# A change to a kernel

A Trainium2 kernel in Tile. Each change is traced through the code before it is run; then its result is given, and at the end why.

## The inputs

From the reference program:

~~~python
D_MODEL = 1024
BATCH = 1
SEQ = 256
DEPTH = 1
MEM_LEN = 256
HEAD_DIM = 64
MIX_WIDTH = D_MODEL
DA_WIDTH = MIX_WIDTH // 2
SB_WIDTH = MIX_WIDTH - DA_WIDTH
DA_HEADS = DA_WIDTH // (2 * HEAD_DIM)
DA_V = 2 * HEAD_DIM
SB_HEADS = SB_WIDTH // HEAD_DIM
DA_Q_COLS = DA_HEADS * 2 * HEAD_DIM
DA_K_COLS = DA_HEADS * 2 * HEAD_DIM
DA_V_COLS = DA_HEADS * DA_V
SB_COLS = SB_HEADS * HEAD_DIM
IN_COLS = DA_Q_COLS + DA_K_COLS + DA_V_COLS + 3 * SB_COLS
ROT_DIM = HEAD_DIM // 4
ROPE_THETA = 500000.0
X_HEADS = 4
X_HEAD_DIM = D_MODEL // X_HEADS
D_FF = 4 * D_MODEL
Q_BLOCK = 128
EPS = 1e-6
ROPE_THETA_2 = 10000.0
NORM_EPS = 1e-6
NEG = -1e30
NSA_HEADS = 12
NSA_KV_GROUPS = 3
NSA_HPG = NSA_HEADS // NSA_KV_GROUPS
CMP_BLOCK = 32
CMP_STRIDE = 16
CMP_HIDDEN = 256
SLC_BLOCK = 64
SLC_TOPK = 16
WIN_SIZE = 512
SLC_Q_BLOCK = 64
WIN_Q_BLOCK = 128
DIL_PAIRS = ((128, 1), (512, 4), (2048, 16))
DIL_GROUPS = len(DIL_PAIRS)
DIL_HPG = 4
DIL_HEADS = DIL_GROUPS * DIL_HPG
def setup_inputs(seed=0):
    out = dict(first_inputs(seed))
    for name, value in second_inputs(seed + 1).items():
        if name != "x":
            out[name + "_2"] = value
    return out
def setup_inputs(seed=0):
    import zlib
    import numpy as np
    out = dict(_drawn_inputs(seed))
    spreads = {}
    factors = {'lambda_k1': 3.127,
     'lambda_q2': 3.306,
     'g_subln': 4.834,
     'g_cross': 8.0,
     'g_mem': 8.0,
     'g_mlp': 3.211,
     'norm1_g_2': 7.557,
     'q_norm_a_2': 8.0,
     'k_norm_cmp_2': 8.0,
     'k_norm_slc_2': 8.0,
     'k_norm_win_2': 8.0,
     'cmp_k_pos_2': 5.913,
     'q_norm_b_2': 8.0,
     'k_norm_b_2': 8.0,
     'norm2_g_2': 8.825,
     'cmp_v_pos_2': 6.064}
    for name, (base, spread) in spreads.items():
        noise = np.random.default_rng([zlib.crc32(name.encode()), seed]).standard_normal(out[name].shape)
        drawn = base * np.exp(spread * noise) if base else spread * noise
        out[name] = __import__('jax').numpy.asarray(drawn.astype(out[name].dtype))
    for name, factor in factors.items():
        out[name] = (out[name] * factor).astype(out[name].dtype)
    return out
~~~

## The kernel

This version passes the check below. Parts that the changes do not touch are left out, as marked.

~~~python
import math
from contextlib import ExitStack
import numpy as np
import concourse.bass as bass
import concourse.tile as tile
from concourse import mybir
F32 = mybir.dt.float32
F32R = mybir.dt.float32r
I32 = mybir.dt.int32
AF = mybir.ActivationFunctionType
ALU = mybir.AluOpType
AX = mybir.AxisListType
PSUM = bass.MemoryType.PSUM
P = 128
T = 256
NT = 2
D = 1024
KC = 8
HD = 64
# ... lines 20 to 26 left out
NSA_H = 12
NSA_G = 3
# ... lines 29 to 35 left out
def shape_constants():
# ... lines 37 to 42 left out
    for w, d in DIL:
        parts = []
        for qo, ko in ((P, P), (P, 0)):
            diff = (q + qo) - (k + ko)
            ok = (diff >= 0) & (diff <= w) & (diff % d == 0)
            parts.append(np.where(ok, 0.0, BIG).astype(np.float32))
        rows.append(np.concatenate(parts, 1))
    c["masks"] = np.stack(rows, 1)
# ... lines 51 to 54 left out
    c["cmpmask"] = np.stack([np.where(okc, 0.0, BIG), np.where(okc, 1.0, 0.0)], 1).astype(np.float32)
# ... lines 56 to 64 left out
    c["ropec"] = np.tile(cs(cc), (NSA_G, 1, 1))
    c["inv1"] = np.power(np.float32(500000.0), -np.arange(0, 16, 2, dtype=np.float32) / np.float32(16)).astype(
        np.float32)[None, :]
    c["headsel"] = (np.arange(64)[:, None] // 16 == np.arange(4)[None, :]).astype(np.float32)
    return c
def two_pi_pieces():
    rest, out = 2 * math.pi, []
    for _ in range(4):
        e = math.floor(math.log2(rest)) - 6
        p = math.floor(rest / 2.0 ** e) * 2.0 ** e
        out.append(p)
# ... lines 76 to 82 stand in the diff
    def __init__(self, *gens):
        self.gens, self.debt = list(gens), 0.0
    def fill(self, us):
        self.debt += us
        while self.debt > 0 and self.gens:
            try:
                self.debt -= next(self.gens[0])
            except StopIteration:
                self.gens.pop(0)
        if not self.gens:
            self.debt = 0.0
    def flush(self):
        self.fill(1e9)
# ... lines 96 to 98 left out
class Builder:
    def __init__(self, ctx, tc, I, O):
        self.tc, self.nc, self.I, self.O = tc, tc.nc, I, O
# ... lines 102 to 105 left out
        self.ps = tp("psum", 1, space=PSUM)
# ... lines 107 to 120 left out
    def t(self, shape, tag, bufs=None, dt=F32, pool=None):
        self.n += 1
        name = f"{tag}_{self.n}"
        if bufs is None:
            n = int(np.prod(shape[1:]))
            _, tag, bufs = next(c for c in self.CLASSES if c[0] >= n)
        return (pool or self.sp).tile(list(shape), dt, name=name, tag=tag, bufs=bufs)
    def G(self, shape=(P, 512)):
        return self.t(shape, "G", 3, pool=self.ps)
    def Z(self, shape=(P, 512)):
        return self.t(shape, "Z", 2, pool=self.ps)
    def X(self, shape=(P, 512)):
        return self.t(shape, "X", 2, pool=self.ps)
    def Oo(self, shape=(P, 512)):
        return self.t(shape, "O", 1, pool=self.ps)
    def const(self, name, shape, dt=F32, src=None, temp=None):
        t = self.t(shape, temp, self.NP if temp == "p" else None) if temp else self.cp.tile(
# ... lines 138 to 140 left out
    NRAW, NPART, NP = 2, 9, 10
    def wunit(self, src, j, n, dmas=1):
        nc = self.nc
        raw = self.t([P, j, n], "wraw", self.NRAW, pool=self.wp)
        for i in range(dmas):
            js = slice(i * j // dmas, (i + 1) * j // dmas)
# ... lines 147 to 149 left out
        for j0 in range(0, j, rows):
            for c0 in range(0, n, cols):
# ... lines 152 to 154 left out
                nc.scalar.activation(hi, r, AF.Copy)
# ... lines 156 to 161 left out
    def wcols_ahead(self, w, c0):
# ... lines 163 to 167 left out
        for j in range(0, KC, 2):
            self.split1(hi[:, j:j + 2], lo[:, j:j + 2], raw[:, j:j + 2])
# ... lines 170 to 174 left out
    def mm3(self, out, w, x, first, last):
        mm = self.nc.tensor.matmul
        mm(out, w[0], x[0], start=first, stop=False, skip_group_check=True)
        mm(out, w[0], x[1], start=False, stop=False, skip_group_check=True)
        mm(out, w[1], x[0], start=False, stop=last, skip_group_check=True)
# ... lines 180 to 185 left out
    def split(self, hi, lo, chunk, gain, ks):
        for k in ks:
            self.split1(hi[:, k], lo[:, k], chunk(k), None if gain is None else gain[:, k:k + 1])
    def split1(self, hi, lo, c, g=None, scale=None):
        nc = self.nc
        if g is None and scale is None:
            nc.scalar.activation(hi, c, AF.Copy)
            nc.vector.tensor_tensor(out=lo, in0=c, in1=hi, op=ALU.subtract)
        else:
            s = g if g is not None else scale
            nc.scalar.activation(hi, c, AF.Copy, scale=s)
            nc.vector.scalar_tensor_tensor(out=lo, in0=c, scalar=s, in1=hi, op0=ALU.mult, op1=ALU.subtract)
# ... lines 198 to 207 left out
    def gemm_n(self, u, x, n, outs, where=None):
# ... lines 209 to 214 left out
        mm = self.nc.tensor.matmul
        for k in range(KC):
            w = u(k)
            for tt in range(NT):
                ts_ = slice(tt * P, (tt + 1) * P)
                first = k == 0 and (tt == 0 or 2 * n > 512)
                mm(outs[tt], x[0][:, k, ts_], w[0], start=first, stop=False, skip_group_check=True)
                mm(outs[tt], x[0][:, k, ts_], w[1], start=False, stop=False, skip_group_check=True)
                mm(outs[tt], x[1][:, k, ts_], w[0], start=False, stop=(k == KC - 1), skip_group_check=True)
            yield 0.00256 * n
    def acc_new(self):
        return [self.Z((P, 2, T)), self.X((P, 2, T)), self.Z((P, 2, T)), self.X((P, 2, T))]
    def acc_add(self, acc, w, j, x, first, last, ms=range(KC)):
        for m in ms:
            self.mm3(acc[m // 2][:, m % 2], w(j, m * P, m * P + P), x, first=(first and m % 2 == 0), last=last)
    def sumsq(self, x, gain2=None, square=None, whole=False):
        nc = self.nc
        acc = self.t([P, T], "ss")
        acc2 = None if gain2 is None else self.t([P, 2, T], "ss2")
        for k in range(0, KC, 2):
            s = self.t([P, 2, T], "sq2")
            if gain2 is not None:
# ... lines 237 to 239 left out
                if k:
                    nc.vector.tensor_tensor(out=acc2, in0=acc2, in1=s2, op=ALU.add)
# ... lines 242 to 245 left out
            if k == 0:
                nc.gpsimd.tensor_tensor(out=acc, in0=s[:, 0], in1=s[:, 1], op=ALU.add)
            elif k < KC - 2 or whole:
                for j in range(2):
                    nc.gpsimd.tensor_tensor(out=acc, in0=acc, in1=s[:, j], op=ALU.add)
        accs = [acc] if whole else [acc, s[:, 0], s[:, 1]]
        return accs if gain2 is None else (accs, [acc2[:, 0], acc2[:, 1]])
    def rsqrt(self, out, in_, scale):
# ... lines 254 to 256 left out
        nc.vector.tensor_scalar(out=v, in0=in_, scalar1=scale, scalar2=EPS, op0=ALU.mult, op1=ALU.add)
# ... lines 258 to 261 left out
        nc.vector.scalar_tensor_tensor(out=out, in0=v, scalar=1.5, in1=y, op0=ALU.add, op1=ALU.mult)
    def rstd_n(self, accs, n, tag):
        ps = self.Oo()
        for i, parts in enumerate(accs):
            for tt in range(NT):
                for j, a in enumerate(parts):
# ... lines 268 to 281 left out
    def row(self, r, tag):
        ps = self.Oo()
# ... lines 284 to 289 left out
        self.nc.scalar.activation(out, ps[:, :T], AF.Copy)
        return out
    def rstd_t(self, acc, n, tag):
        ps = self.Oo()
# ... lines 294 to 297 left out
    def transpose(self, out, in_):
        n = in_.shape[0]
        self.nc.tensor.transpose(out, in_, self.ident[:n, :n])
    def setup(self):
        nc, I = self.nc, self.I
# ... lines 303 to 311 left out
        self.g = {n: gains[:, 8 * i:8 * i + 8] for i, n in enumerate(GAINS)}
# ... lines 313 to 315 left out
        self.one = self.cp.tile([P, 1], F32, name="one")
# ... lines 317 to 323 left out
    def setup2(self):
        self.tri = self.const("tri", [P, P])
        self.masks = self.const("masks", [P, 4, 256])
        self.rope1()
        self.lam()
    def rope1(self):
        nc = self.nc
        pos = self.const("pos", [P, NT], I32)
        inv = self.const("inv1", [P, 8], src=self.I["inv1"].to_broadcast([P, 8]))
# ... lines 333 to 339 left out
        nc.vector.tensor_scalar(out=n, in0=ang, scalar1=1.0 / (2 * math.pi), scalar2=magic, op0=ALU.mult, op1=ALU.add)
        nc.vector.tensor_scalar(out=n, in0=n, scalar1=-magic, scalar2=None, op0=ALU.add)
        for p in two_pi_pieces():
            nc.vector.scalar_tensor_tensor(out=ang, in0=n, scalar=-p, in1=ang, op0=ALU.mult, op1=ALU.add)
# ... lines 344 to 348 left out
        self.with_tables("trig_and_small", nc.scalar.activation(pin, ang, AF.Copy), [lambda: nc.scalar.activation(self.sin1, ang, AF.Sin),
                                                lambda: nc.scalar.activation(n, ang, AF.Sin, scale=0.5)])
        nc.vector.tensor_tensor(out=n, in0=n, in1=n, op=ALU.mult)
        nc.vector.tensor_scalar(out=self.cos1, in0=n, scalar1=-2.0, scalar2=1.0, op0=ALU.mult, op1=ALU.add)
    def lam(self):
        nc = self.nc
        v = self.const("lambdas", [P, 4, HD], src=self.I["lambdas"].to_broadcast([P, 4, HD]), temp="lv")
# ... lines 356 to 359 left out
        nc.vector.tensor_reduce(out=s, in_=p, axis=AX.X, op=ALU.add)
        nc.scalar.activation(s, s, AF.Exp)
        nc.vector.tensor_tensor(out=self.lamb, in0=s[:, 0:1], in1=s[:, 1:2], op=ALU.subtract)
        nc.vector.tensor_scalar(out=self.lamb, in0=self.lamb, scalar1=LAM_INIT, scalar2=None, op0=ALU.add)
    def sb_project(self, act, half, rr, res):
# ... lines 365 to 369 left out
        rb = r[:, None, :].to_broadcast([P, 2, T])
# ... lines 371 to 375 left out
        for tt in range(NT):
            nc.scalar.activation(v[:, tt], o[tt], AF.Copy, scale=rn[:, tt:tt + 1])
        res += [q, k, v]
    def sb_heads(self, q, k, v, ys, F):
        nc, mm = self.nc, self.nc.tensor.matmul
        heads = [(c, a, slice(64 * a, 64 * a + 64)) for c in range(2) for a in range(2)]
        e = self.t([P, 4, 384], "sbe")
        zs = []
        for i, (c, a, rs) in enumerate(heads):
            z = (self.Z, self.X)[i % 2]()
            zs.append(z)
            mm(z[:, 0:256], k[rs, c, 0:P], q[rs, c], start=True, stop=True)
            mm(z[:, 256:384], k[rs, c, P:T], q[rs, c, P:T], start=False, stop=True, skip_group_check=True)
            nc.scalar.activation(e[:, i], z[:, :384], AF.Abs)
        F.fill(3)
        x = nc.scalar.activation(e, e, AF.Exp, scale=-1.0)
        self.with_tables("natural_log", x, [lambda: nc.scalar.activation(e, e, AF.Ln, bias=self.one)])
        F.fill(3)
        ps = []
        for i, z in enumerate(zs):
            s = self.t([P, 384], "p", self.NP)
            nc.vector.scalar_tensor_tensor(out=s, in0=z[:, :384], scalar=0.0, in1=e[:, i], op0=ALU.max, op1=ALU.add)
            for c0 in (0, 256):
                self.strict(s[:, c0:c0 + P])
            F.fill(0.7)
            mm(z[:, 0:256], self.tri, s[:, 0:256], start=False, stop=True, skip_group_check=True)
            mm(z[:, 128:256], self.nones, s[:, 256:384], start=False, stop=True, skip_group_check=True)
            mm(z[:, 256:384], self.tri, s[:, 256:384], start=False, stop=True, skip_group_check=True)
            p = self.t([P, 384], "p", self.NP)
            ps.append(p)
# ... lines 406 to 408 left out
        F.fill(1.5)
        for c in range(2):
            po = self.Oo((P, T))
            for i in (2 * c, 2 * c + 1):
                rs = heads[i][2]
                vs = slice(i * HD, (i + 1) * HD)
                mm(po[rs, P:T], v[:, 1, vs], ps[i][:, 256:384], start=True, stop=False, skip_group_check=True)
                mm(po[rs], v[:, 0, vs], ps[i][:, 0:256], start=False, stop=True, skip_group_check=True)
            self.split1(ys[c][0], ys[c][1], po)
            F.fill(1)
    def strict(self, x):
        self.nc.gpsimd.affine_select(out=x, in_=x, pattern=[[1, P]], compare_op=ALU.is_gt, fill=0.0, base=0,
                                     channel_multiplier=-1)
    def da_project(self, act, rn, res):
# ... lines 423 to 425 left out
        for u in (0, 2, 1, 3):
            o = []
            yield from self.gemm_n(self.wcols(w, 256 * u), act, 256, o)
            for tt in range(NT):
                nc.scalar.activation(qk[:, tt, 4 * u:4 * u + 4], o[tt], AF.Copy, scale=rn[:, tt:tt + 1])
        for u in range(2):
            o = []
            yield from self.gemm_n(self.wcols(w, 1024 + 256 * u), act, 256, o)
            for tt in range(NT):
                nc.scalar.activation(v[u][:, tt], o[tt], AF.Copy, scale=rn[:, tt:tt + 1])
            if u:
                continue
            for tt in range(NT):
                x = qk[:, tt]
                c = self.cos1[:, tt, None, :].to_broadcast([P, 16, 8])
                s = self.sin1[:, tt, None, :].to_broadcast([P, 16, 8])
# ... lines 442 to 447 left out
                nc.vector.tensor_tensor(out=x[:, :, 8:16], in0=a[:, 2], in1=a[:, 3], op=ALU.add)
# ... lines 449 to 460 left out
        ps = (where or self.X)()
# ... lines 462 to 465 left out
        ps = (where or self.X)()
# ... lines 467 to 469 left out
    def scores(self, q, k):
        mm = self.nc.tensor.matmul
        z = self.Z()
        mm(z[:, 0:256], q[:, P:T], k[:, 0:256], start=True, stop=True)
        mm(z[:, 256:384], q[:, 0:P], k[:, 128:256], start=True, stop=True)
        return z
    QS = (slice(0, 256), slice(256, 384))
    def masked_min(self, s, z1, z0, mask, m):
        for i, (z, mk) in enumerate(((z1, mask), (z0, mask[:, 0:P]))):
            self.nc.vector.tensor_tensor_reduce(out=s[:, self.QS[i]], in0=z, in1=mk, scale=1.0,
                                                scalar=3e38, op0=ALU.add, op1=ALU.min, accum_out=m[:, i:i + 1])
    def exps(self, s, m, sums):
        for i, sl in enumerate(self.QS):
            self.nc.scalar.activation(s[:, sl], s[:, sl], AF.Exp, scale=-1.0, bias=m[:, i:i + 1],
                                      accum_out=sums[:, i:i + 1])
    def scale_rows(self, p, f):
        a, b = self.QS
        self.nc.vector.tensor_scalar(out=p[:, a], in0=p[:, a], scalar1=f[:, 0:1], scalar2=None, op0=ALU.mult)
        self.nc.scalar.activation(p[:, b], p[:, b], AF.Copy, scale=f[:, 1:2])
    def probs_t(self, p):
        ps = self.X()
        self.transpose(ps[:, 0:P], p[:, 256:384])
        self.transpose(ps[:, P:T], p[:, P:T])
        self.transpose(ps[:, T:T + P], p[:, 0:P])
        pt = self.t([P, 384], "pt", 3)
        self.nc.scalar.activation(pt, ps[:, :384], AF.Copy)
        return pt
    def pv(self, po, v0, v1, pt, first, last):
        mm = self.nc.tensor.matmul
        mm(po[:, P:T], v1, pt[:, 256:384], start=first, stop=False, skip_group_check=True)
        mm(po, v0, pt[:, 0:256], start=False, stop=last, skip_group_check=True)
    def da_scores(self, q, k):
        nc = self.nc
        ps_, sums = [], self.t([P, 2, 2], "sum")
        for c in range(2):
            rs = slice(64 * c, 64 * c + 64)
# ... lines 506 to 512 left out
        nc.vector.reciprocal(out=r, in_=sums)
        nc.vector.tensor_scalar(out=r[:, 1], in0=r[:, 1], scalar1=self.lamb, scalar2=None, op0=ALU.mult)
        p0, p1 = ps_
        self.scale_rows(p1, r[:, 1])
        for i, sl in enumerate(self.QS):
# ... lines 518 to 520 left out
    def da_values(self, p, v0, v1, yh, yl, F):
        nc = self.nc
        pt = self.probs_t(p)
        F.fill(0.8)
        po = self.Oo((P, T))
        self.pv(po, v0, v1, pt, True, True)
        o = self.t([P, T], "dao")
        s = self.t([P, T], "sq")
        nc.scalar.activation(o, po, AF.Copy)
        nc.scalar.activation(s, po, AF.Square)
        F.fill(1)
        r = self.rstd_t(s, P, "dar")
        nc.vector.scalar_tensor_tensor(out=o, in0=o, scalar=self.gsub, in1=r, op0=ALU.mult, op1=ALU.mult)
        self.split1(yh, yl, o)
    def mem_project(self, mact, rr, mk, mv):
        nc, w = self.nc, self.I["w_xkv"]
        for u in range(4):
# ... lines 538 to 540 left out
            nc.vector.tensor_tensor(out=mk[:, 2 * u:2 * u + 2], in0=o[0], in1=mr[:, None, :].to_broadcast([P, 2, T]),
                                    op=ALU.mult)
        for u in range(4):
            o = []
            yield from self.gemm_n(self.wcols(w, D + 256 * u), mact, 256, o)
            for tt in range(NT):
                nc.scalar.activation(mv[:, tt, 256 * u:256 * u + 256], o[tt], AF.Copy, scale=mrn[:, tt:tt + 1])
    def rr(self, ss, tag):
        got = []
        def get():
            if not got:
                r = self.rstd_n([ss], D, tag + "n")
# ... lines 553 to 555 left out
    def mem_act(self):
# ... lines 557 to 560 left out
        ss = self.t([P, T], "ss")
        for k in range(0, KC, 2):
# ... lines 563 to 567 left out
            if k == 0:
                nc.gpsimd.tensor_tensor(out=ss, in0=s[:, 0], in1=s[:, 1], op=ALU.add)
            else:
                for j in range(2):
                    nc.gpsimd.tensor_tensor(out=ss, in0=ss, in1=s[:, j], op=ALU.add)
        return (hi, lo), [ss]
    def out_rows(self, wsrc, order, x, first, acc=None, evac=None):
        acc = acc or self.acc_new()
        for i, u in enumerate(order):
# ... lines 577 to 586 left out
    def block1(self):
        nc, I = self.nc, self.I
# ... lines 589 to 593 left out
        yc = lambda k: (y[0][:, k], y[1][:, k])
# ... lines 595 to 597 left out
        F = Filler(self.sb_project(act, 1, rr, sb[1]))
        self.sb_heads(*sb[0], [yc(4), yc(5)], F)
        F.flush()
        da = []
        F = Filler(self.da_project(act, rr()[1], da))
        self.sb_heads(*sb[1], [yc(6), yc(7)], F)
        mact, mss = self.mem_act()
        F.flush()
        mk = self.t([P, KC, T], "mk")
        mv = self.t([P, NT, D], "mv")
        F = Filler(self.mem_project(mact, self.rr(mss, "mrb"), mk, mv))
        qk, v = da
        qT, kT = self.da_transposed(qk)
        F.fill(1)
        ps_ = {}
        for h in range(DA_H + 1):
            if h < DA_H:
                ps_[h] = self.da_scores(qT[h], kT[h])
                F.fill(2.5)
            if h:
                g = h - 1
                vs = slice(g % 2 * P, (g % 2 + 1) * P)
                self.da_values(ps_.pop(g), v[g // 2][:, 0, vs], v[g // 2][:, 1, vs], *yc(g), F)
                F.fill(2.5)
        F.flush()
        h1 = self.t([P, KC, T], "h")
        def evac(mp, o):
            sl = slice(2 * mp, 2 * mp + 2)
            nc.vector.tensor_tensor(out=h1[:, sl], in0=o, in1=x[:, sl], op=ALU.add)
        self.out_rows(I["w_out"], (2, 3, 0, 1), yc, True, evac=evac)
        return self.cross(h1, mk, mv)
    def cross(self, h, mk, mv):
        nc, I = self.nc, self.I
# ... lines 631 to 638 left out
        def q_out(u):
            nc.vector.scalar_tensor_tensor(out=q[:, 2 * u:2 * u + 2], in0=outs[u], scalar=-1.0 / 16,
                                           in1=rr()[0][:, None, :].to_broadcast([P, 2, T]), op0=ALU.mult, op1=ALU.mult)
# ... lines 642 to 649 left out
        self.cross_values(p.pop(0), mv, 0, o)
# ... lines 651 to 653 left out
        self.cross_values(p.pop(1), mv, 1, o)
        p[3] = self.cross_scores(q, mk, 3)
        self.cross_values(p.pop(2), mv, 2, o)
        self.cross_values(p.pop(3), mv, 3, o)
        h2 = self.t([P, KC, T], "h")
        def evac(mp, a):
            sl = slice(2 * mp, 2 * mp + 2)
            nc.vector.tensor_tensor(out=h2[:, sl], in0=a, in1=h[:, sl], op=ALU.add)
        self.out_rows(I["w_xo"], range(4), oc, True, evac=evac)
        return h2
    def cross_scores(self, q, mk, h):
        nc, mm = self.nc, self.nc.tensor.matmul
        z = self.Z((P, 2, T))
        for tt in range(NT):
            for j in range(2):
                mm(z[:, tt], q[:, 2 * h + j, tt * P:(tt + 1) * P], mk[:, 2 * h + j], start=(j == 0), stop=(j == 1))
        m = self.t([P, 2], "mx")
        nc.vector.tensor_reduce(out=m, in_=z, axis=AX.X, op=ALU.min)
# ... lines 672 to 676 left out
        nc.vector.reciprocal(out=s, in_=s)
# ... lines 678 to 680 left out
    def cross_values(self, p, mv, h, o):
        nc, mm = self.nc, self.nc.tensor.matmul
        ps = self.X((P, 2, T))
        for kt in range(NT):
            for tt in range(NT):
                self.transpose(ps[:, kt, tt * P:(tt + 1) * P], p[:, tt, kt * P:(kt + 1) * P])
        pt = self.t([P, 2, T], "xpt")
        nc.scalar.activation(pt, ps, AF.Copy)
        po = self.Oo((P, 2, T))
        for j in range(2):
            for kt in range(NT):
                mm(po[:, j], mv[:, kt, (2 * h + j) * P:(2 * h + j + 1) * P], pt[:, kt], start=(kt == 0), stop=(kt == 1))
        self.split1(o[0][:, 2 * h:2 * h + 2], o[1][:, 2 * h:2 * h + 2], po)
    def mlp(self, h, gain, w_up, w_down, finish, aside=None):
# ... lines 695 to 697 left out
        ss, = self.sumsq(h, whole=True)
        a = {}
        def relu2(u, o):
# ... lines 701 to 707 left out
            self.split1(hi, lo, s)
# ... lines 709 to 716 left out
        for u in range(2, nu):
            run(self.gemm_t([self.wcols(w_up, 256 * u)], act, outs))
            relu2(u, outs[u])
            acc = self.out_rows(w_down, [u - 2], lambda k: a.pop(k), u == 2, acc)
            if aside:
                aside(u)
            if u == 2:
                r = self.rstd_t(ss, D, "rb")
# ... lines 725 to 727 left out
    def mlp_residual(self, h, out):
        nc = self.nc
        def finish(mp, acc, r2):
            sl = slice(2 * mp, 2 * mp + 2)
            t = self.t([P, 2, T], "mt", 2)
            nc.vector.tensor_tensor(out=t, in0=acc, in1=r2[:, None, :].to_broadcast([P, 2, T]), op=ALU.mult)
            nc.vector.tensor_tensor(out=out[:, sl], in0=t, in1=h[:, sl], op=ALU.add)
        return finish
    def before_block2(self, u):
# ... lines 737 to 741 left out
        if u == 13:
            self.ahead.append(self.wcols_ahead(w, 0))
    def setup_block2(self):
        nc, cp = self.nc, self.cp
        hg = self.const("headgains", [P, 6, HD], src=self.I["headgains"].to_broadcast([P, 6, HD]), temp="p")
        rope = self.const("rope2", [P, NT, 2, 32], temp="rope")
        self.ropec = self.const("ropec", [48, 2, 32])
        self.cmpmask = self.const("cmpmask", [P, 2, 2, 16])
# ... lines 750 to 755 left out
        for i in range(5):
# ... lines 757 to 759 left out
            self.rt.append(r)
# ... lines 761 to 764 left out
    def rope_table(self, out, g, cs):
        nc, n = self.nc, out.shape[0]
        two = lambda ap: ap.rearrange("p (a b) -> p a b", a=2)
        nc.vector.tensor_tensor(out=two(out[:, 0]), in0=two(g), in1=cs[:, 0, None, :].to_broadcast([n, 2, 32]),
# ... lines 769 to 772 left out
    def norm_rope(self, xs, tabs, outs, H):
# ... lines 774 to 778 left out
        ss = self.t([n, nt, H], "nss")
        rs = self.t([n, nt, H], "nrs")
        view = (lambda ap: ap) if len(dims) == 3 else (lambda ap: ap.rearrange("p (a h) d -> p a h d", a=dims[1]))
        v2 = (lambda ap: ap) if len(dims) == 3 else (lambda ap: ap.rearrange("p (a h) -> p a h", a=dims[1]))
        for tt, x in enumerate(xs):
            nc.scalar.activation(view(sq[:, tt].rearrange("p (h d) -> p h d", d=HD)), x, AF.Square)
        nc.vector.tensor_reduce(out=ss, in_=sq.rearrange("p t (h d) -> p t h d", d=HD), axis=AX.X, op=ALU.add)
        self.rsqrt(rs, ss, 1.0 / HD)
        for tt, x in enumerate(xs):
            xn = sq[:, tt].rearrange("p (h d) -> p h d", d=HD)
            r = v2(rs[:, tt])
            r = r[:, :, None].to_broadcast(dims) if len(dims) == 3 else r[:, :, :, None].to_broadcast(dims)
            nc.vector.tensor_tensor(out=view(xn), in0=x, in1=r, op=ALU.mult)
            b = self.t([n, H, HD], "nrb", 2)
            for i in range(2):
                o, f = slice(32 * i, 32 * i + 32), slice(32 - 32 * i, 64 - 32 * i)
                tab = tabs(tt, 1)
                tab = tab[:, None, o].to_broadcast([n, H, 32]) if len(tab.shape) == 2 else tab[:, :, o]
                nc.vector.tensor_tensor(out=b[:, :, o], in0=xn[:, :, f], in1=tab, op=ALU.mult)
            tab = tabs(tt, 0)
            tab = tab[:, None, :].to_broadcast([n, H, HD])
            nc.vector.tensor_tensor(out=xn, in0=xn, in1=tab, op=ALU.mult)
            nc.vector.tensor_tensor(out=outs[tt], in0=xn, in1=b, op=ALU.add)
    def blocks(self, kc2, v0, pos):
# ... lines 803 to 805 left out
        for g in range(3):
# ... lines 807 to 809 left out
            for j0, x in ((0, lo), (8, hi)):
                nc.vector.tensor_tensor(out=bk[:, j0:j0 + 8, g, 0:NCMP], in0=x,
                                        in1=pos[:, j0:j0 + 8, None].to_broadcast([P, 8, NCMP]), op=ALU.add)
        b2 = self.t([P, 16, 112], "bkh", dt=F32R)
        bv = bk.rearrange("p j g c -> p j (g c)")
        nc.vector.tensor_copy(b2[:, :, 48:64], self.zero.to_broadcast([P, 16, 16]))
        self.split1(b2[:, :, 0:48], b2[:, :, 64:112], bv)
        return b2
    def compress(self, b2, w1, res):
        nc = self.nc
        o = self.G()
        mm = nc.tensor.matmul
        for half in range(2):
            w = self.wunit(w1[half * 1024:(half + 1) * 1024, :].rearrange("(k p) n -> p k n", p=P), 8, 256)
            for k in range(8):
                kk = 8 * half + k
                wk = w(k)
                mm(o[0:112, 0:256], b2[:, kk], wk[0], start=(kk == 0), stop=False)
                mm(o[0:112, 0:256], b2[:, kk], wk[1], start=False, stop=(kk == 15))
# ... lines 829 to 831 left out
        nc.scalar.activation(t, o[64:112, 0:256], AF.Copy)
        nc.vector.tensor_tensor(out=x, in0=o[0:48, 0:256], in1=t, op=ALU.add)
        nc.scalar.activation(t, x, AF.Square)
        nc.vector.tensor_scalar(out=t, in0=t, scalar1=0.044715, scalar2=1.0, op0=ALU.mult, op1=ALU.add)
        nc.vector.tensor_tensor(out=t, in0=t, in1=x, op=ALU.mult)
        nc.vector.tensor_scalar(out=t, in0=t, scalar1=-50.0, scalar2=None, op0=ALU.max)
        ps = self.X()
# ... lines 839 to 844 left out
        nc.vector.tensor_scalar(out=e, in0=e, scalar1=1.0, scalar2=None, op0=ALU.add)
        nc.vector.reciprocal(out=e, in_=e)
        nc.vector.tensor_tensor(out=g.rearrange("p m c -> p (m c)"), in0=ps[:, 96:192], in1=e, op=ALU.mult)
        res.append(g)
    def nsa_project(self, act, rr, res, q0):
# ... lines 850 to 852 left out
        yield from self.gemm_t([self.ahead[0]], act, o, where=self.Z)
        yield from self.gemm_t([self.wcols(w, 1024, 128)], act, o, 1, self.Z)
        rb, rrn = rr()
        outs = [o[0][:, 0], o[0][:, 1], o[1][:, 0]]
        for i, o in enumerate(outs):
            for a in range(2):
                rs = slice(64 * a, 64 * a + 64)
                nc.vector.tensor_tensor(out=kc2[0:64, 2 * i + a], in0=o[rs], in1=rb[rs], op=ALU.mult)
                nc.vector.tensor_tensor(out=kc2[64:128, 2 * i + a, 0:255], in0=o[rs, 1:256], in1=rb[rs, 1:256],
# ... lines 862 to 864 left out
        kv = self.t([P, NT, 804], "kv")
        res += [kc2, kv]
        for u in range(3):
            o = []
            yield from self.gemm_n(self.wcols(w, 1152 + 268 * u, 268), act, 268, o, self.X if u == 1 else None)
            for tt in range(NT):
                nc.scalar.activation(kv[:, tt, 268 * u:268 * u + 268], o[tt], AF.Copy, scale=rrn[:, tt:tt + 1])
    def nsa_keys(self, kv):
        nc = self.nc
        gate = self.t([P, 3, NSA_H, 2], "gate")
        e = self.t([P, NT, 36], "gatee")
        nc.scalar.activation(e, kv[:, :, 768:804], AF.Exp, scale=-1.0)
        nc.vector.tensor_scalar(out=e, in0=e, scalar1=1.0, scalar2=None, op0=ALU.add)
        for tt in range(NT):
            nc.vector.reciprocal(out=gate[:, :, :, 1 - tt], in_=e[:, tt].rearrange("p (h b) -> p b h", b=3))
        kn = [self.t([P, 6, 2, HD], "kn") for _ in range(NT)]
# ... lines 881 to 887 stand in the diff
                for dst, h in ((kts, g), (ktw, 3 + g)):
# ... lines 889 to 895 stand in the diff
            mm(o[0:48, 0:HD], hk[:, m], self.w2k[:, m], start=(m == 0), stop=(m == 1))
        kc = self.t([48, 1, HD], "kcn")
        nc.scalar.activation(kc[:, 0], o[0:48, 0:HD], AF.Copy)
        kcn = self.t([48, 1, 2, HD], "kcd")
        self.norm_rope([kc], lambda tt, i: self.rtc[:, i], [kcn[:, :, 0]], 1)
# ... lines 901 to 907 stand in the diff
                [P, 3, 4, 16]))
        o = self.Oo()
        for g in range(3):
            for m in range(2):
                mm(o[0:64, g * HD:(g + 1) * HD], rep[:, m, g].rearrange("p r c -> p (r c)"), self.w2v[:, m],
                   start=(m == 0), stop=(m == 1))
        vx = self.t([64, 3, 4, HD], "vx")
# ... lines 915 to 921 stand in the diff
        ss = self.t([P, NT, 6], "nss")
        rs = self.t([P, NT, 6], "nrs")
        for tt, x in enumerate(xs):
            nc.scalar.activation(sq[:, tt].rearrange("p (a h d) -> p a h d", a=2, d=HD), x, AF.Square)
        nc.vector.tensor_reduce(out=ss, in_=sq.rearrange("p t (h d) -> p t h d", d=HD), axis=AX.X, op=ALU.add)
        self.rsqrt(rs, ss, 1.0 / HD)
        for tt, x in enumerate(xs):
            xn = sq[:, tt].rearrange("p (a h d) -> p a h d", a=2, d=HD)
            nc.vector.tensor_tensor(out=xn, in0=x, in1=rs[:, tt].rearrange("p (a h) -> p a h", a=2)[
                :, :, :, None].to_broadcast([P, 2, 3, HD]), op=ALU.mult)
            b = self.t([P, 6, HD], "nrb", 2)
            for j in range(2):
                tab = self.rt[1 + j][:, tt]
                hs = slice(3 * j, 3 * j + 3)
                for i in range(2):
                    o, f = slice(32 * i, 32 * i + 32), slice(32 - 32 * i, 64 - 32 * i)
                    nc.vector.tensor_tensor(out=b[:, hs, o], in0=xn[:, j, :, f],
                                            in1=tab[:, 1, None, o].to_broadcast([P, 3, 32]), op=ALU.mult)
                nc.vector.tensor_tensor(out=xn[:, j], in0=xn[:, j], in1=tab[:, 0, None, :].to_broadcast([P, 3, HD]),
                                        op=ALU.mult)
            x6 = sq[:, tt].rearrange("p (h d) -> p h d", d=HD)
            for i in range(2):
                nc.vector.tensor_tensor(out=kn[tt][:, :, i], in0=x6, in1=b, op=ALU.add)
    def nsa_queries(self, act, rrn, g, res, w=None):
        nc = self.nc
        q = self.t([P, NT, 4, HD], "qn")
        o = []
        yield from self.gemm_n(w or self.wcols(self.I["w_in_2"], 256 * g), act, 256, o)
        for tt in range(NT):
            nc.scalar.activation(q[:, tt], o[tt], AF.Copy, scale=rrn[:, tt:tt + 1])
        qs = [q[:, tt] for tt in range(NT)]
        self.norm_rope(qs, lambda tt, i: self.rt[0][:, tt, i], qs, 4)
        qt = self.t([P, 2, T], "qt")
        res += [qt, q]
# ... lines 956 to 991 stand in the diff
        cz3 = cz.rearrange("p r i c -> p (r i) c")
        nc.vector.tensor_tensor(out=cz3, in0=cz3, in1=mb, op=ALU.subtract)
        nc.scalar.activation(cz, cz, AF.Exp, scale=-1.0)
        sc = self.t([P, R, 2], "mx")
        nc.vector.tensor_reduce(out=sc, in_=cz, axis=AX.X, op=ALU.add)
        nc.vector.reciprocal(out=sc, in_=sc)
        nc.vector.tensor_tensor(out=sc, in0=sc, in1=gate[:, 0, R * g:R * g + R], op=ALU.mult)
# ... lines 999 to 1026 stand in the diff
        def transposed(n, i):
            xt = self.t([P, 3, T], "dxt")
            for g in range(3):
                (self.q_pair_t, self.k_pair_t)[i](xt[:, g], [nat[n][:, tt, 2 * g:2 * g + 2] for tt in range(NT)], WH(self))
                yield 0.4
            nat[n] = xt
        for u in range(9):
            o = []
            while 384 * len(nat) < 256 * (u + 1):
                nat.append(self.t([P, NT, 6, HD], "dn"))
            yield from self.gemm_n(self.wcols(w, 256 * u), act, 256, o)
            c = 256 * u
            while c < 256 * (u + 1):
                e = min(256 * (u + 1), (c // 384 + 1) * 384)
                x = nat[c // 384].rearrange("p t h d -> p t (h d)")
                for tt in range(NT):
                    nc.scalar.activation(x[:, tt, c % 384:c % 384 + e - c], o[tt][:, c - 256 * u:e - 256 * u], AF.Copy,
                                         scale=rrn[:, tt:tt + 1])
                i, pair = c // 384 % 3, c // 1152
                if e % 384 == 0 and i < 2:
                    xs = [nat[c // 384][:, tt] for tt in range(NT)]
                    self.norm_rope(xs, lambda tt, j: self.rt[3 + i][:, tt, j], xs, 6)
                    late.append((u + LATE, transposed(c // 384, i)))
                c = e
            while late and late[0][0] <= u:
                yield from late.pop(0)[1]
            if u >= 4 and 0 not in res and len(late) <= (u > 4):
                res[0] = nat[0:3]
# ... lines 1055 to 1092 stand in the diff
        gates.append(g)
        for u in range(4):
            o = []
            yield from self.gemm_t([self.wcols(self.I["w_in_2"], base + 256 * u)], act, o)
            nc.vector.tensor_tensor(out=g[:, 2 * u:2 * u + 2], in0=o[0], in1=rb[:, None, :].to_broadcast([P, 2, T]),
                                    op=ALU.mult)
    def block2(self, h):
        nc, I = self.nc, self.I
        hc = lambda k: h[:, k]
        act = self.act(hc, self.gg)
        ss, ss2 = self.sumsq(h, self.g["g_final"])
        rf, rrn = self.rstd_n([ss, ss2], D, "rrn")
        rb = self.row(rrn, "rb")
        rr = lambda: (rb, rrn)
        res = []
        qs = [[], [], []]
        run(self.nsa_project(act, rr, res, qs[0]))
        kc2, kv = res
        hk, hv = [], []
        keys = self.nsa_keys(kv)
        bs = [self.blocks(kc2, 0, self.pos_k), self.blocks(kc2, 3, self.pos_v)]
        F = Filler(self.nsa_queries(act, rrn, 1, qs[1]), self.compress(bs[0], I["cmp_k_w1_2"], hk),
                   self.nsa_queries(act, rrn, 2, qs[2]), self.compress(bs[1], I["cmp_v_w1_2"], hv))
        F.fill(FA)
# ... lines 1117 to 1137 stand in the diff
            nc.vector.scalar_tensor_tensor(out=h[:, k], in0=h[:, k], scalar=self.g["g_final"][:, k:k + 1],
                                           in1=rf, op0=ALU.mult, op1=ALU.mult)
        pin = self.t([P, 1], "pin")
        x = nc.scalar.activation(pin, gates[1][:, KC - 1, 0:1], AF.Copy)
        self.with_tables("exp_and_others", x, [lambda g=g: nc.scalar.activation(g, g, AF.Tanh, scale=0.5)
                                                for g in gates])
        mx = (self.t([P, KC, T], "acth", dt=F32R), self.t([P, KC, T], "actl", dt=F32R))
        def evac_a(mp, o):
            g = gates[0][:, 2 * mp:2 * mp + 2]
            nc.vector.scalar_tensor_tensor(out=g, in0=g, scalar=1.0, in1=o, op0=ALU.add, op1=ALU.mult)
        def evac_b(mp, o):
            sl = slice(2 * mp, 2 * mp + 2)
            g = gates[1][:, sl]
            nc.vector.scalar_tensor_tensor(out=g, in0=g, scalar=1.0, in1=o, op0=ALU.add, op1=ALU.mult)
            nc.vector.tensor_tensor(out=g, in0=g, in1=gates[0][:, sl], op=ALU.add)
            self.split1(mx[0][:, sl], mx[1][:, sl], g, scale=0.5)
        self.out_rows(I["w_o_a_2"], range(3), yc, True, evac=evac_a)
        acc = self.acc_new()
        w = self.wrows(I["w_o_b_2"], 0)
        for mp in range(4):
            for j in range(2):
                self.acc_add(acc, w, j, yc(6 + j), j == 0, j == 1, (2 * mp, 2 * mp + 1))
            evac_b(mp, acc[mp])
        x3 = self.t([P, KC, T], "h")
        def evac(mp, o):
            sl = slice(2 * mp, 2 * mp + 2)
            nc.vector.tensor_tensor(out=x3[:, sl], in0=o, in1=h[:, sl], op=ALU.add)
        self.out_rows(I["w_out_2"], range(4), lambda k: (mx[0][:, k], mx[1][:, k]), True, evac=evac)
        return x3
    def out_residual(self, h, out):
        nc = self.nc
        def finish(mp, acc, r2):
            sl = slice(2 * mp, 2 * mp + 2)
            t = self.t([P, 2, T], "mt")
            nc.vector.tensor_tensor(out=t, in0=acc, in1=r2[:, None, :].to_broadcast([P, 2, T]), op=ALU.mult)
            nc.vector.tensor_tensor(out=t, in0=t, in1=h[:, sl], op=ALU.add)
# ... lines 1174 to 1214 left out
~~~

## The check

Each version is built for the chip and then run in the instruction-level simulator with its race detector on. The run must end, and the outputs must be finite and agree with the reference within bounds. A version can fail by a data race, a semaphore race, a deadlock, NaN or inf, wrong values, a read of memory that it has not written, or a refusal by the build. The simulator fills memory that was never written with NaN and refuses most reads of bytes that still belong to an earlier tile. Tile gives a tile its slot at its first write; tiles of one tag take their slots in the order in which the code first writes them, while other ready work may be reordered; a deadlock over slots is found when the kernel is built. The race detector takes semaphore waits and drains, with what follows from them, as order. Queue order serves between TensorE's matmuls and transposes, except in the row-tile case below; on another engine it does not order a compute instruction's write after an earlier compute instruction's read, whatever the distance. It also counts as data races, when nothing orders them, two engines on one PSUM bank and 32-partition quadrant, reads included; two matmuls from different row tiles of one tiling mode into one bank and quadrant; and two Pool instructions in which different Q7 cores both read or both write the same 16 partitions, the cores being counted from each operand's start partition. A wait on an engine's compute instruction covers its earlier compute instructions. Most reads of SBUF or PSUM bytes last written under another tensor's name are refused, padding included.

## Change 1, to the kernel above

~~~diff
--- before.py
+++ after.py
@@ -76,7 +76,8 @@
         rest -= p
     out.append(rest)
     return out
-FA, FB = 12, 4
+FA, FB = 6, 4
+U0, U1, U2, U3, U4 = 1, 1, 1, 1, 1
 LATE = 2
 WH = lambda b: b.X
 class Filler:
@@ -881,7 +882,7 @@
         xs = [kv[:, tt, 0:768].rearrange("p (a b) -> p a b", b=384)[:, :, 0:192].rearrange("p a (h d) -> p a h d", d=HD)
               for tt in range(NT)]
         self.norm_rope_k(xs, kn)
-        kts = self.t([P, 3, 272], "kts")
+        kts = self.t([P, 3, 256], "kts")
         ktw = self.t([P, 3, 256], "ktw")
         def transposed():
             for g in range(3):
@@ -889,7 +890,7 @@
                     self.k_pair_t(dst[:, g, 0:256], [kn[tt][:, h] for tt in range(NT)])
             return kts, ktw, gate
         return transposed
-    def cmp_keys(self, hk, hv, kts):
+    def cmp_keys(self, hk, hv):
         nc, mm = self.nc, self.nc.tensor.matmul
         o = self.Oo()
         for m in range(2):
@@ -901,7 +902,8 @@
         nc.vector.tensor_copy(kcn[:, :, 1], kcn[:, :, 0])
         ps = self.X()
         self.transpose(ps[:, 0:48], kcn.rearrange("p a b d -> p (a b d)"))
-        nc.vector.tensor_copy(kts[:, :, 256:272], ps[:, 0:48].rearrange("p (g c) -> p g c", c=16))
+        kct = self.t([P, 48], "kct")
+        nc.scalar.activation(kct, ps[:, 0:48], AF.Copy)
         rep = self.t([P, 2, 3, 4, 16], "hvrep")
         for m in range(2):
             nc.vector.tensor_copy(rep[:, m], hv[:, m].rearrange("p (g c) -> p g c", c=16)[:, :, None, :].to_broadcast(
@@ -915,7 +917,7 @@
         ov = o[0:64, 0:192].rearrange("p (g d) -> p g d", d=HD)
         for h in range(4):
             nc.scalar.activation(vx[:, :, h], ov, AF.Copy, scale=self.headsel[:, h:h + 1])
-        return vx
+        return kct, vx
     def norm_rope_k(self, xs, kn):
         nc = self.nc
         sq = self.t([P, NT, 6 * HD], "nsq")
@@ -956,36 +958,18 @@
     def nsa_queries_t(self, qt, q):
         for c in range(2):
             self.q_pair_t(qt[:, c], [q[:, tt, 2 * c:2 * c + 2] for tt in range(NT)])
-    def nsa_group(self, g, qt, kv, kts, ktw, vx, gate, yc, F, us):
-        nc, mm = self.nc, self.nc.tensor.matmul
-        R = 4
+    def nsa_cmp(self, g, qt, kct, gate):
+        nc, R = self.nc, 4
         cz = self.t([P, R, 2, 16], "cz")
-        sums = self.t([P, 2, R, 2], "sum")
-        mask = self.masks[:, 0]
-        ps_ = {}
-        for r in range(R):
-            rs = slice(64 * (r % 2), 64 * (r % 2) + 64)
-            q = qt[rs, r // 2]
-            z = self.Z()
-            mm(z[:, 0:272], q[:, P:T], kts[rs, g], start=True, stop=True)
-            mm(z[:, 272:416], q[:, 0:P], kts[rs, g, P:272], start=True, stop=True)
-            s = self.t([P, 384], "p", self.NP)
-            m = self.t([P, 2], "mx")
-            self.masked_min(s, z[:, 0:256], z[:, 272:400], mask, m)
-            nc.vector.tensor_tensor(out=cz[:, r], in0=z[:, 128:416].rearrange("p (a b) -> p a b", b=144)[:, :, 128:144],
-                                    in1=self.cmpmask[:, 0], op=ALU.add)
-            self.exps(s, m, sums[:, 0, r])
-            ps_[0, r] = s
-            z = self.scores(q, ktw[rs, g])
-            s = self.t([P, 384], "p", self.NP)
-            m = self.t([P, 2], "mx")
-            self.masked_min(s, z[:, 0:256], z[:, 256:384], mask, m)
-            self.exps(s, m, sums[:, 1, r])
-            ps_[1, r] = s
-            F.fill(us)
-        f = self.t([P, 2, R, 2], "rec")
-        nc.vector.reciprocal(out=f, in_=sums)
-        nc.vector.tensor_tensor(out=f, in0=f, in1=gate[:, 1:3, R * g:R * g + R], op=ALU.mult)
+        for a in range(2):
+            rs = slice(64 * a, 64 * a + 64)
+            z = self.Z((P, 2, 2, 16))
+            for c in range(2):
+                for i in range(2):
+                    nc.tensor.matmul(z[:, c, i], qt[rs, c, (1 - i) * P:(2 - i) * P], kct[rs, 16 * g:16 * g + 16],
+                                     start=(c == 0 and i == 0), stop=True, skip_group_check=True)
+            nc.vector.tensor_tensor(out=cz[:, a::2], in0=z, in1=self.cmpmask[:, 0:1].to_broadcast([P, 2, 2, 16]),
+                                    op=ALU.add)
         m = self.t([P, R, 2], "mx")
         nc.vector.tensor_reduce(out=m, in_=cz, axis=AX.X, op=ALU.min)
         mb = m.rearrange("p r i -> p (r i)")[:, :, None].to_broadcast([P, 2 * R, 16])
@@ -999,28 +983,48 @@
         nc.vector.tensor_tensor(out=cz3, in0=cz3, in1=sc.rearrange("p r i -> p (r i)")[:, :, None].to_broadcast(
             [P, 2 * R, 16]), op=ALU.mult)
         pc = self.t([P, 2, R, 16], "pc")
+        nc.vector.tensor_tensor(out=pc.rearrange("p i r c -> p r i c"), in0=cz,
+                                in1=self.cmpmask[:, 1:2].to_broadcast([P, R, 2, 16]), op=ALU.mult)
+        return pc
+    def nsa_cmp_t(self, pc):
+        pct = self.t([64, T], "pct")
+        ps = self.X()
         for i in range(2):
-            nc.vector.tensor_tensor(out=pc[:, i], in0=cz[:, :, i], in1=self.cmpmask[:, 1, i, None, :].to_broadcast(
-                [P, R, 16]), op=ALU.mult)
-        pct = self.t([64, T], "pct")
-        for c in range(2):
-            po = self.Oo((P, T))
-            for r in (2 * c, 2 * c + 1):
-                rs = slice(64 * (r % 2), 64 * (r % 2) + 64)
-                for b in range(2):
-                    p = ps_[b, r]
-                    self.scale_rows(p, f[:, b, r])
-                    pt = self.probs_t(p)
-                    F.fill(us / 2)
-                    vs = slice(192 + 384 * b + HD * g, 192 + 384 * b + HD * g + HD)
-                    self.pv(po[rs], kv[:, 0, vs], kv[:, 1, vs], pt, b == 0, False)
-                if r == 0:
-                    ps = self.X()
-                    for i in range(2):
-                        self.transpose(ps[0:64, (1 - i) * P:(2 - i) * P], pc[:, i].rearrange("p r c -> p (r c)"))
-                    nc.scalar.activation(pct, ps[0:64, :T], AF.Copy)
-                mm(po[rs], vx[:, g, r], pct, start=False, stop=True, skip_group_check=True)
-            self.split1(*yc(2 * g + c), po)
+            self.transpose(ps[0:64, (1 - i) * P:(2 - i) * P], pc[:, i].rearrange("p r c -> p (r c)"))
+        self.nc.scalar.activation(pct, ps[0:64, :T], AF.Copy)
+        return pct
+    def nsa_scores(self, g, c, qt, kts, ktw, gate, F, us):
+        nc = self.nc
+        sums = self.t([P, 2, 2, 2], "sum")
+        ps_ = {}
+        for b, kt in enumerate((kts, ktw)):
+            for a in range(2):
+                rs = slice(64 * a, 64 * a + 64)
+                z = self.scores(qt[rs, c], kt[rs, g])
+                s = self.t([P, 384], "p", self.NP)
+                m = self.t([P, 2], "mx")
+                self.masked_min(s, z[:, 0:256], z[:, 256:384], self.masks[:, 0], m)
+                self.exps(s, m, sums[:, b, a])
+                ps_[a, b] = s
+                F.fill(us)
+        f = self.t([P, 2, 2, 2], "rec")
+        nc.vector.reciprocal(out=f, in_=sums)
+        h = 4 * g + 2 * c
+        nc.vector.tensor_tensor(out=f, in0=f, in1=gate[:, 1:3, h:h + 2], op=ALU.mult)
+        return ps_, f
+    def nsa_values(self, g, c, ps_, f, kv, vx, pct, y, F, us):
+        po = self.Oo((P, T))
+        for a in range(2):
+            rs = slice(64 * a, 64 * a + 64)
+            for b in range(2):
+                p = ps_[a, b]
+                self.scale_rows(p, f[:, b, a])
+                pt = self.probs_t(p)
+                F.fill(us)
+                vs = slice(192 + 384 * b + HD * g, 192 + 384 * b + HD * g + HD)
+                self.pv(po[rs], kv[:, 0, vs], kv[:, 1, vs], pt, b == 0, False)
+            self.nc.tensor.matmul(po[rs], vx[:, g, 2 * c + a], pct, start=False, stop=True, skip_group_check=True)
+        self.split1(*y, po)
     def dil_project(self, act, rrn, res):
         nc, w = self.nc, self.I["w_dil"]
         nat, late = [], []
@@ -1055,38 +1059,33 @@
         for _, g in late:
             yield from g
         res[1] = nat[3:6]
-    def dil_pair(self, qt, kt, v, y, F, us):
-        nc = self.nc
-        po = self.Oo((P, T))
-        heads = []
-        for a in range(2):
-            rs = slice(64 * a, 64 * a + 64)
-            ms = self.t([P, 3, 2], "mx")
-            ss = []
-            for g in range(3):
-                z = self.scores(qt[rs, g], kt[rs, g])
-                s = self.t([P, 384], "p", self.NP)
-                self.masked_min(s, z[:, 0:256], z[:, 256:384], self.masks[:, 1 + g], ms[:, g])
-                ss.append(s)
-                F.fill(us / 2)
-            m = self.t([P, 2], "mx")
-            nc.vector.tensor_reduce(out=m, in_=ms.rearrange("p g i -> p i g"), axis=AX.X, op=ALU.min)
-            sums = self.t([P, 3, 2], "sum")
-            for g in range(3):
-                self.exps(ss[g], m, sums[:, g])
-            f = self.t([P, 2], "rec")
-            nc.vector.tensor_reduce(out=f, in_=sums.rearrange("p g i -> p i g"), axis=AX.X, op=ALU.add)
-            nc.vector.reciprocal(out=f, in_=f)
-            heads.append((ss, f))
-        for a, (ss, f) in enumerate(heads):
-            rs = slice(64 * a, 64 * a + 64)
-            for g in range(3):
-                self.scale_rows(ss[g], f)
-                pt = self.probs_t(ss[g])
-                F.fill(us / 2)
-                vs = slice(2 * g + a, 2 * g + a + 1)
-                self.pv(po[rs], v[:, 0, 2 * g + a], v[:, 1, 2 * g + a], pt, g == 0, g == 2)
-        self.split1(*y, po)
+    def dil_scores(self, a, qt, kt, F, us):
+        nc = self.nc
+        rs = slice(64 * a, 64 * a + 64)
+        ms = self.t([P, 3, 2], "mx")
+        ss = []
+        for g in range(3):
+            z = self.scores(qt[rs, g], kt[rs, g])
+            s = self.t([P, 384], "p", self.NP)
+            self.masked_min(s, z[:, 0:256], z[:, 256:384], self.masks[:, 1 + g], ms[:, g])
+            ss.append(s)
+            F.fill(us)
+        m = self.t([P, 2], "mx")
+        nc.vector.tensor_reduce(out=m, in_=ms.rearrange("p g i -> p i g"), axis=AX.X, op=ALU.min)
+        sums = self.t([P, 3, 2], "sum")
+        for g in range(3):
+            self.exps(ss[g], m, sums[:, g])
+        f = self.t([P, 2], "rec")
+        nc.vector.tensor_reduce(out=f, in_=sums.rearrange("p g i -> p i g"), axis=AX.X, op=ALU.add)
+        nc.vector.reciprocal(out=f, in_=f)
+        return ss, f
+    def dil_values(self, a, po, ss, f, v, F, us):
+        rs = slice(64 * a, 64 * a + 64)
+        for g in range(3):
+            self.scale_rows(ss[g], f)
+            pt = self.probs_t(ss[g])
+            F.fill(us)
+            self.pv(po[rs], v[:, 0, 2 * g + a], v[:, 1, 2 * g + a], pt, g == 0, g == 2)
     def gate_project(self, act, rb, base, gates):
         nc = self.nc
         g = self.t([P, KC, T], "gm")
@@ -1117,21 +1116,43 @@
         kts, ktw, gate = keys()
         F.fill(FB)
         self.nsa_queries_t(*qs[0])
-        F.flush()
-        vx = self.cmp_keys(hk[0], hv[0], kts)
+        F.fill(1)
         y = (self.t([P, KC, T], "acth", dt=F32R), self.t([P, KC, T], "actl", dt=F32R))
         yc = lambda k: (y[0][:, k], y[1][:, k])
         dil, gates = {}, []
+        sc, pct = {}, {}
+        sc[0, 0] = self.nsa_scores(0, 0, qs[0][0], kts, ktw, gate, F, U0)
+        sc[0, 1] = self.nsa_scores(0, 1, qs[0][0], kts, ktw, gate, F, U0)
+        F.flush()
         F = Filler(self.gate_project(act, rb, 4260, gates), self.dil_project(act, rrn, dil),
                    self.gate_project(act, rb, 5284, gates))
+        kct, vx = self.cmp_keys(hk[0], hv[0])
+        F.fill(2)
+        pc = self.nsa_cmp(0, qs[0][0], kct, gate)
         for g in range(NSA_G):
-            if g:
-                self.nsa_queries_t(*qs[g])
-            self.nsa_group(g, qs[g][0], kv, kts, ktw, vx, gate, yc, F, 2.0)
+            if g + 1 < NSA_G:
+                self.nsa_queries_t(*qs[g + 1])
+            F.fill(1)
+            pct = self.nsa_cmp_t(pc)
+            for c in range(2):
+                self.nsa_values(g, c, *sc.pop((g, c)), kv, vx, pct, yc(2 * g + c), F, U2)
+                if g + 1 < NSA_G:
+                    sc[g + 1, c] = self.nsa_scores(g + 1, c, qs[g + 1][0], kts, ktw, gate, F, U1)
+                    if c == 0:
+                        pc = self.nsa_cmp(g + 1, qs[g + 1][0], kct, gate)
+                else:
+                    while 0 not in dil:
+                        F.fill(1.0)
+                    sc[0, c] = self.dil_scores(c, *dil[0][:2], F, U3)
         for pair in range(2):
-            while pair not in dil:
-                F.fill(1.0)
-            self.dil_pair(*dil[pair], yc(6 + pair), F, 2.0)
+            po = self.Oo((P, T))
+            for a in range(2):
+                self.dil_values(a, po, *sc.pop((pair, a)), dil[pair][2], F, U4)
+                if pair == 0:
+                    while 1 not in dil:
+                        F.fill(1.0)
+                    sc[1, a] = self.dil_scores(a, *dil[1][:2], F, U3)
+            self.split1(*yc(6 + pair), po)
         F.flush()
         rf = self.row(rf, "rf")
         for k in range(KC):
~~~

### Trace

1. Hunks in order.
- `FA` 12 to 6; `U0..U4 = 1`: fill amounts only.
- `kts` width 272 to 256.
- `cmp_keys` drops `kts`; new tile `kct` [P,48], written by ScalarE from an X tile; returns `kct, vx`.
- `nsa_group` splits into `nsa_cmp` (Z tile (P,2,2,16), `cz`, `pc`), `nsa_cmp_t` (X, `pct`), `nsa_scores` (Z, tag "p", `sums`, `f`) and `nsa_values` (O, X, "pt").
- `dil_pair` splits into `dil_scores` and `dil_values`; `po` moves to the caller.
- `block2`: the first `F.flush()` moves behind two `nsa_scores`; `y` is created earlier; scores run one stage ahead of values.

2. Tag "p", `NP = 10`. Does the look-ahead exceed the slots? After `sc[0, 0]` and `sc[0, 1]`: 8 live. g=0, c=0: values read 4 (4 live), `sc[1, 0]` adds 4 (8); c=1 the same. g=2, c=0: 8 to 4, `dil_scores` adds 3 (7); c=1: 7 to 3, plus 3 (6). The pair loop swings between 6 and 3. `hg` in `setup_block2` uses `temp="p"`; its readers are left out. Peak is 8, or 9 with `hg`, and each new write follows in code the reads that free a slot.

3. Keys of `sc`. (0,0) and (0,1) are popped at g=0 and refilled at g=2 by `sc[0, c] = self.dil_scores(c, ...)`. (1,c) are set at g=0, popped at g=1, set again for pair 0 and popped for pair 1. Each pop finds a value of the right kind.

4. Z (2 slots) and X (2 slots). `nsa_project`, which holds Z, is `run` to the end first. Each `z` of `scores` is read by `masked_min` before the next `F.fill`. In `probs_t` and `nsa_cmp_t` the X tile is copied out before any fill, and `dil_project`'s `transposed` takes X through `WH` inside one call. No Z or X tile is held across a fill.

5. O (1 slot). Is O requested while a `po` is open? `po` stays open over `F.fill` in `nsa_values` and in the pair loop. The second filler holds `gate_project` and `dil_project`; its printed `norm_rope` and `rsqrt` lines call no `Oo`. The default pool of `gemm_n` and `gemm_t` is left out. `dil_scores` and `nsa_cmp` use Z only. `cmp_keys` takes O twice, before the first `po`, and both tiles are read inside it.

6. `hk[0]`, `hv[0]`, `qs[1]`, `qs[2]`: `F.flush()` precedes `cmp_keys` and `nsa_queries_t(*qs[g + 1])`, so the lists are filled. `qs[0]` is first used at the same point as before. `qt` of group g+1 is written by `nsa_queries_t` at the top of trip g, ahead of `nsa_scores(g + 1, ...)` and `nsa_cmp(g + 1, ...)`.

7. `nsa_cmp` matmuls. Each `a` gets its own `z`, so row tiles 0:64 and 64:128 never share a live bank; the second tile's slot waits on the earlier tile's VectorE read if it is reused. `start=(c == 0 and i == 0)` writes columns 0:16 on all 128 partitions. The Trainium skill, PSUM — Partial Sum Buffer, states that this flag clears the written-bits of the whole bank on the quadrants written, and that a later matmul without it overwrites where the bit is clear. Columns 16:32, 32:48 and 48:64 are therefore overwritten, and all 64 columns are written before `in0=z`.

8. Indices. Old: head r took `qt[rs, r // 2]` with `rs` from `r % 2`, so r = 2c+a. `cz[:, a::2]` index c is r = a+2c. Old i=0 was columns 256:272 from `q[:, P:T]`; new i=0 is `(1 - 0) * P:(2 - 0) * P` = 128:256. `kct[rs, 16g:16g+16]` equals the old `kts[rs, g, 256:272]`, since `(g c)` with c=16 puts g=2 at 32:48. `cmpmask[:, 0:1]` is [P,1,2,16], broadcast over c, with i aligned. `pc` viewed `p r i c` matches `cz` and `cmpmask[:, 1:2]`; each has three free dims and one start partition. The mapping is preserved.

9. `nsa_scores` with 256-wide `kts`. `scores` computes `q[:, P:T]` against `k[:, 0:256]` and `q[:, 0:P]` against `k[:, 128:256]`, the same key columns as old `kts[rs, g, P:272]` restricted to outputs 272:400. `sums[:, b, a]`, `f[:, b, a]` and `gate[:, 1:3, h:h + 2]` with h = 4g+2c (last: 10:12 of 12) agree in shape [P,2,2,2]. `kts[:, g, 0:256]` is fully written by `k_pair_t`.

10. `nsa_values` accumulation. a=0: `pv` with `first` clears quadrants 0–1 and writes 128:256; the next matmul overwrites 0:128 and adds on 128:256; b=1 and the `vx` matmul add. a=1 repeats on quadrants 2–3. The `vx`/`pct` matmul is row tile 0:64 following full-row `pv` matmuls, a different tiling mode, and the two `vx` matmuls share a row tile and write different quadrants. `vx[:, g, 2 * c + a]` is head r. `dil_values` has the same group, with `g == 0` per half; interleaved `dil_scores` touch Z only, so the O bits survive.

11. Row-tile alternation in `nsa_scores`: a=0 and a=1 matmuls are now adjacent, each on its own `self.Z()` tile. Two live tiles hold different banks, and a reused slot waits for `masked_min`, which itself waited for the earlier matmul.

12. Class slots. Tiles without `bufs` share slots by size through `CLASSES`, which is left out. Lifetimes grow. `f` (8 words, or 2 for dilated) now lives across the next scores call; two are live, as in old `dil_pair`. `kct` (48 words) lives through g=2's `nsa_cmp`. `pc` (128) lives beside `cz` as before, but also across a values and a scores call and the fills. `y` is first written in `nsa_values`, after the flush. `dil[0]` is produced while `kts`, `ktw` and `qt` still have readers: the loop `while 0 not in dil` at g=2, c=0 comes after the last scores on `kts`/`ktw` (trip g=1), while `kv`, `vx` and `pct` are still to be read at c=1. Old code forced `dil[0]` only after `kv` was finished. Likewise `while 1 not in dil` runs with `dil[0]` wholly live (kt/qt finished, `v` still read), where the old code had finished pair 0. So `nat` entries of both pairs are live, against "dn" and "dxt" slot counts that are not printed. The old filler could also run ahead through `F.fill` during pair 0, and `res[0]` is set at u≥4, when `nat[3]` already exists. Whether a class runs out cannot be counted from the printed lines.

13. The second filler now starts `gate_project` (`gm`, 2048 words) after the flush and after `bs` are consumed by `compress`; only `F.fill(2)` comes earlier relative to the old order. No new large tile appears, so SBUF growth is small.

14. Weighing. No index, written-bit, bank or named-tag fault follows from the printed lines. The riskiest new access is the four-matmul write of `z` in `nsa_cmp`, closed by `start=(c == 0 and i == 0)` on a tile private to each `a`. The open risk is a slot deadlock at build from the earlier forcing of `dil[0]` and `dil[1]`, which rests on unprinted slot counts. The forecast is a pass.

Verdict before the run: it passes the check (chance of passing: 66 in 100).

### Result

The version passed the check.

## Why change 1 passed

A near version failed with a data race:

~~~text
PsumBankConflict: PSUM bank conflict (core 0): PE WRITE(Z_1146_6542) and the earlier PE WRITE(Z_1146_6542) both use PSUM bank 4, partitions 0-31, and nothing orders them: the earlier instruction is PE instruction #3836 and engine PE is only synchronized with PE instructions through #3831. PSUM collision: two Tensor Engine matmuls from different row tiles (stationary operands at SBUF partitions 0 and 64, tiling mode 64x128) write the same PSUM bank quadrant (partitions 0-127 and 0-127) without ordering. The PE array runs different row tiles of one tiling mode concurrently; on trn2 this is NRT error 1004 (PSUM_COLLISION) at 4 or more fp32 columns per matmul and silently wrong sums at 1-2 colum [cut]
~~~

From that version to this one:

~~~diff
--- before.py
+++ after.py
@@ -961,12 +961,14 @@
     def nsa_cmp(self, g, qt, kct, gate):
         nc, R = self.nc, 4
-        z = self.Z((P, R, 2, 16))
-        for r in range(R):
-            rs = slice(64 * (r % 2), 64 * (r % 2) + 64)
-            for i in range(2):
-                self.nc.tensor.matmul(z[:, r, i], qt[rs, r // 2, (1 - i) * P:(2 - i) * P], kct[rs, 16 * g:16 * g + 16],
-                            start=(r == 0 and i == 0), stop=True, skip_group_check=True)
         cz = self.t([P, R, 2, 16], "cz")
-        nc.vector.tensor_tensor(out=cz, in0=z, in1=self.cmpmask[:, 0:1].to_broadcast([P, R, 2, 16]), op=ALU.add)
+        for a in range(2):
+            rs = slice(64 * a, 64 * a + 64)
+            z = self.Z((P, 2, 2, 16))
+            for c in range(2):
+                for i in range(2):
+                    nc.tensor.matmul(z[:, c, i], qt[rs, c, (1 - i) * P:(2 - i) * P], kct[rs, 16 * g:16 * g + 16],
+                                     start=(c == 0 and i == 0), stop=True, skip_group_check=True)
+            nc.vector.tensor_tensor(out=cz[:, a::2], in0=z, in1=self.cmpmask[:, 0:1].to_broadcast([P, 2, 2, 16]),
+                                    op=ALU.add)
         m = self.t([P, R, 2], "mx")
         nc.vector.tensor_reduce(out=m, in_=cz, axis=AX.X, op=ALU.min)
@@ -996,7 +998,7 @@
         sums = self.t([P, 2, 2, 2], "sum")
         ps_ = {}
-        for a in range(2):
-            rs = slice(64 * a, 64 * a + 64)
-            for b, kt in enumerate((kts, ktw)):
+        for b, kt in enumerate((kts, ktw)):
+            for a in range(2):
+                rs = slice(64 * a, 64 * a + 64)
                 z = self.scores(qt[rs, c], kt[rs, g])
                 s = self.t([P, 384], "p", self.NP)
~~~

The exposed place is the new `nsa_cmp`, whose matmuls take their stationary operand from `qt[rs, ...]` at partition 0 or 64 and write all 128 partitions of a Z tile. The deciding rule is in the message, and the Trainium skill, PSUM — Partial Sum Buffer, states it too: matmuls from different row tiles of one tiling mode must not write one bank and quadrant unordered, since queue order does not separate them, and trn2 raises error 1004 at 4 or more fp32 columns per matmul.

The near version put all four heads in one `z = self.Z((P, R, 2, 16))`, with `rs` from `r % 2`. The message names one tile on both sides, `Z_1146_6542`, with stationary operands at partitions 0 and 64 in mode 64x128. It numbers only the earlier matmul, #3836. Among the printed lines, that `z` is the only Z tile written from both row tiles, by heads of opposite `r % 2`. The other difference, the swapped loops in `nsa_scores`, leaves one Z tile per `scores` call either way.

Here `z = self.Z((P, 2, 2, 16))` stands inside `for a in range(2)`, so each row tile writes its own tile, and two live tiles never share a bank. A reused Z slot waits for the earlier tile's VectorE read, which waited for its matmuls. The old `nsa_group` was protected the same way, by Z tiles private to each head. `start=(c == 0 and i == 0)` lets the three later 16-column blocks overwrite. This version on a chip: not run.

The trace in hindsight. Step 7 decided it: a private `z` per `a` keeps row tiles 0:64 and 64:128 out of one bank, which is the fault the near version hit. Step 14 named the same write as riskiest, with the written-bit flag put ahead of the bank separation. Step 12 is false in two places: at `while 0 not in dil` the code has no reader of `kts`, `ktw` or `qt` left, the last being in trip g=1, and at `while 1 not in dil` `dil[0]` is not wholly live, since only its `v` is still read. Step 13 is false in saying that only `F.fill(2)` comes earlier: the fills in those two loops also come earlier than in the old order. Step 2 (readers of `hg`), step 5 (default pool of `gemm_n` and `gemm_t`) and steps 12 and 13 (`CLASSES`) rested on left-out lines. The pass settles them for the build and the simulator: no slot deadlock from the earlier forcing of `dil[0]` and `dil[1]` or from an O request inside an open `po`, enough space.

To carry over. When a change gathers 64-row matmuls of several heads into PSUM, check that stationary operands starting at partition 0 and at partition 64 do not write the same bank and quadrant: writes from different row tiles of one tiling mode must go to different banks or quadrants, as with a PSUM tile for each row tile, or have a wait or an explicit drain between them.
